# A change to a kernel

A Trainium2 kernel in Tile. Each change is traced through the code before it is run; then its result is given, and at the end why.

## The inputs

From the reference program:

~~~python
D_MODEL = 1024
BATCH = 1
SEQ = 512
DEPTH = 1
N_BRANCH = 4
MIX = D_MODEL // 4
ML_HEADS = 4
ML_DH = MIX // ML_HEADS
ML_CHUNK = 64
GLA_HEADS = 4
GLA_DH = MIX // GLA_HEADS
GLA_RANK = 16
GLA_TAU = 16.0
GLA_CHUNK = 16
CONF_WIDTH = 31
SC_WIDTH = 3
FFN_WIDTH = 3
FFN_HIDDEN = ((8 * D_MODEL // 3 + 255) // 256) * 256
EPS = 1e-6
IN_SPLITS = (
    ("ml_q", MIX), ("ml_k", MIX), ("ml_v", MIX), ("ml_o", MIX),
    ("ml_i", ML_HEADS), ("ml_f", ML_HEADS),
    ("gla_q", MIX), ("gla_k", MIX), ("gla_v", MIX), ("gla_r", MIX), ("gla_a", GLA_RANK),
    ("conf", 2 * MIX),
    ("sc", 3 * MIX),
    ("gate", N_BRANCH * D_MODEL),
)
IN_WIDTH = sum(w for _, w in IN_SPLITS)
POOL_WIDTH = D_MODEL // 2
POOL_GROUPS = 4
POOL_GROUP_DIM = POOL_WIDTH // POOL_GROUPS
POOL_WINDOWS = (2, 4, 8, 16)
N_HEADS = 8
HEAD_DIM = 64
ATTN_WIDTH = N_HEADS * HEAD_DIM
ROT_DIM = HEAD_DIM // 4
ROPE_THETA = 500000.0
IDX_HEADS = 8
IDX_DIM = 64
TOPK_MAX = 256
Q_BLOCK = 128
def setup_inputs(seed=0):
    out = dict(first_inputs(seed))
    for name, value in second_inputs(seed + 1).items():
        if name != "x":
            out[name + "_2"] = value
    return out
def setup_inputs(seed=0):
    import zlib
    import numpy as np
    out = dict(_drawn_inputs(seed))
    spreads = {}
    factors = {'tm_post_g': 3.066,
     'cm_post_g': 3.112,
     'ml_i_bias': 64.0,
     'ml_norm_g': 7.443,
     'gla_a_bias': 6.866,
     'gla_norm_g': 6.089,
     'conf_dw_b': 8.0,
     'conf_ln_g': 6.412,
     'conf_ln_b': 34.152,
     'conf_out_b': 25.09,
     'merge_gate_b': 8.0,
     'conv_b_2': 4.422,
     'norm_mix_g_2': 2.955,
     'norm_ffn_g_2': 3.384}
    for name, (base, spread) in spreads.items():
        noise = np.random.default_rng([zlib.crc32(name.encode()), seed]).standard_normal(out[name].shape)
        drawn = base * np.exp(spread * noise) if base else spread * noise
        out[name] = __import__('jax').numpy.asarray(drawn.astype(out[name].dtype))
    for name, factor in factors.items():
        out[name] = (out[name] * factor).astype(out[name].dtype)
    return out
~~~

## The kernel

This version passes the check below. Parts that the changes do not touch are left out, as marked.

~~~python
from contextlib import ExitStack
import numpy as np
import concourse.bass as bass
import concourse.tile as tile
from concourse import mybir
from concourse._compat import with_exitstack
F32 = mybir.dt.float32
F32R = mybir.dt.float32r
I32 = mybir.dt.int32
AF = mybir.ActivationFunctionType
ALU = mybir.AluOpType
AX = mybir.AxisListType
PSUM = bass.MemoryType.PSUM
S = 512
D = 1024
KT = D // 128
FF = 2816
KF = FF // 128
EPS = 1e-6
AHEAD = 400
HALVES = ((0, 256), (256, 512))
NEG = -1.0e30
FILL = -3.0e38
MARK = -3.4e38
VECS = [
    ("tm_pre_g", 8), ("tm_post_g", 8), ("cm_pre_g", 8), ("cm_post_g", 8), ("ada_b", 48), ("c", 8),
    ("if_bias", 1), ("ml_norm_g", 2), ("gla_a_bias", 2), ("gla_norm_g", 2),
    ("conf_dw_w", 62), ("conf_dw_b", 2), ("conf_ln_g", 2), ("conf_ln_b", 2), ("conf_out_b", 8),
    ("sc_dw_w", 6), ("merge_gate_b", 32), ("ffn_dw_w", 132),
    ("norm_mix_g_2", 8), ("pool_scale_2", 4), ("norm_ffn_g_2", 8), ("conv_w_2", 132), ("conv_b_2", 44),
]
VOFF = {}
_o = 0
for _n, _w in VECS:
    VOFF[_n] = _o
    _o += _w
VTOT = _o
VSTART = 88
MT1 = ["gq0", "gq1", "gk0", "gk1", "ifa", "ca0", "cg0", "ca1", "cg1", "gv0", "gv1",
       "mq0", "mq1", "mk0", "mk1", "mv0", "mv1", "gr0", "gr1", "mo0", "mo1",
       "sb0", "sc0", "sx0", "sb1", "sc1", "sx1"]
NST = 8
PP, P_Q, P_K, PV0, PV1, PG = 4, 3, 3, 8, 10, (0,0,0,0,0,12,12,12)
NF = 4
ADA_PE = (1,)
WSTEP = (1, 1, 1, 1, 1, 1, 1, 1)
XSTEP = (2, 2, 2, 2, 0, 0, 0, 0)
MT2 = ["ik", "iq0", "iq1", "iq2", "iq3", "p0", "p1", "p2", "p3", "v0", "v1", "v2", "v3",
       "q0", "q1", "q2", "q3", "k0", "k1", "k2", "k3"]
@with_exitstack
def block_kernel(ctx, tc, io, dbg=None):
    nc = tc.nc
    V, A, G, T = nc.vector, nc.scalar, nc.gpsimd, nc.tensor
    const = ctx.enter_context(tc.tile_pool(name="const", bufs=1))
    sm = ctx.enter_context(tc.tile_pool(name="sm", bufs=3))
    wr = ctx.enter_context(tc.tile_pool(name="wr", bufs=3))
    wh = ctx.enter_context(tc.tile_pool(name="wh", bufs=3))
    wl = ctx.enter_context(tc.tile_pool(name="wl", bufs=3))
    hp = ctx.enter_context(tc.tile_pool(name="hp", bufs=1))
    yp = ctx.enter_context(tc.tile_pool(name="yp", bufs=1))
    xp = ctx.enter_context(tc.tile_pool(name="xp", bufs=1))
    ps = ctx.enter_context(tc.tile_pool(name="ps", bufs=1, space=PSUM))
    PSB = {"acc": 3, "pa": 1, "pb": 1, "pc": 1, "tp": 2}
    def bank(tag):
        return ps.tile([128, 512], F32, tag=tag, name=tag, bufs=PSB[tag])
    vec = const.tile([128, VTOT], F32, name="vec")
    cst = const.tile([128, 129], F32, name="cst")
    ones = cst[:, 128:129]
    mod = const.tile([128, 48], F32, name="mod")
    gcols = const.tile([128, 4, 8], F32, name="gcols")
    G.memset(ones, 1.0)
    ident = cst[:, 0:128]
    def vcol(name, j):
        o = VOFF[name] + j
        return vec[:, o:o + 1]
    def vcols(name, n, j=0):
        o = VOFF[name] + j
        return vec[:, o:o + n]
    hmg, htap = vcols("merge_gate_b", 32), vcols("conf_dw_w", 62)
    hln_g, hln_b, hml_g, hgla_g = (vcols(n, 2) for n in ("conf_ln_g", "conf_ln_b", "ml_norm_g", "gla_norm_g"))
    def load_consts():
        nc.sync.dma_start(out=vec[:, VSTART:], in_=io["vec"][:, VSTART:])
        for t in (hmg, htap, hln_g, hln_b, hml_g, hgla_g):
            V.tensor_scalar(t, t, 0.5, None, op0=ALU.mult)
    def dump(name, ap):
        if dbg is not None and name in dbg:
            nc.sync.dma_start(out=dbg[name], in_=ap)
    floor = [0]
    def wraw(src, n=1024):
        raw = wr.tile([128, 1024], F32, tag="raw", name="raw")
        if src is not None:
            nc.sync.dma_start(out=raw[:, :n], in_=src)
        return raw[:, :n]
    def split(hi, lo, src):
        A.activation(hi, src, AF.Copy)
        V.tensor_sub(lo, src, hi.bitcast(F32))
    def wload(src, n=1024):
        with tc.high_priority(offset=max(1, min(AHEAD, tc.cur_priority - floor[0]))):
            raw = wraw(src, n)
            hi = wh.tile([128, 1024], F32R, tag="hi", name="hi")[:, :n]
            lo = wl.tile([128, 1024], F32R, tag="lo", name="lo")[:, :n]
            split(hi, lo, raw)
        return hi, lo
    def mm3(out, wh_, wl_, ah, al, start, stop):
        T.matmul(out, wh_, ah, start=start, stop=False)
        T.matmul(out, wh_, al, start=False, stop=False)
        T.matmul(out, wl_, ah, start=False, stop=stop)
    def gemm_w(acc, w, act, t0, t1, k0=0, k1=KT, last=KT):
        for k in range(k0, k1):
            sl = slice((k - k0) * 128, (k - k0 + 1) * 128)
            mm3(acc, w[0][:, sl], w[1][:, sl], act[0][:, k, t0:t1], act[1][:, k, t0:t1], k == 0, k == last - 1)
    def gemm(src, act):
        acc = bank("acc")
        gemm_w(acc, wload(src), act, 0, 512)
        return acc
    def gemm_t(srcs, act, out):
        kn = KT // len(srcs)
        n = 1024 // kn
        for i, src in enumerate(srcs):
            w = [t.rearrange("p (k n) -> p k n", n=n) for t in wload(src)]
            for b in range(4):
                t = slice(b * 128, (b + 1) * 128)
                for k in range(kn):
                    q = i * kn + k
                    ah, al = act[0][:, q, t], act[1][:, q, t]
                    for m, (a, x_) in enumerate(((ah, w[0]), (ah, w[1]), (al, w[0]))):
                        T.matmul(out[b], a, x_[:, k], start=(q == 0 and m == 0 and b * n % 512 == 0),
                                 stop=(q == KT - 1 and m == 2), skip_group_check=True)
    def hold(w, src):
        with tc.high_priority(offset=AHEAD):
            split(w[0], w[1], wraw(src))
        return w
    class Group:
        def __init__(self, srcs, slots, accs):
            n0 = len(srcs) - len(slots)
            self.accs = accs
            self.w = [wload(s) for s in srcs[:n0]]
            self.todo = list(zip(slots, srcs[n0:]))
            self.done = [[0, 0] for _ in srcs]
        def mm(self, m, k, half, act):
            t0, t1 = HALVES[half]
            sl = slice(k * 128, (k + 1) * 128)
            wh_, wl_ = self.w[m][0][:, sl], self.w[m][1][:, sl]
            a, ah, al = self.accs[m][:, t0:t1], act[0][:, k, t0:t1], act[1][:, k, t0:t1]
            for n, (w_, x_) in enumerate(((wh_, ah), (wh_, al), (wl_, ah))):
                T.matmul(a, w_, x_, start=(k == 0 and n == 0 and half == 0), stop=(k == KT - 1 and n == 2 and half == 1),
                         skip_group_check=True)
        def step(self, k, half, act, nlast=3):
            if self.todo:
                w, src = self.todo.pop(0)
                split(w[0], w[1], wraw(src))
                self.w.append(w)
            if half == 1 and KT - nlast <= k < KT - 1:
                return
            for m in range(len(self.w)):
                for q in range(self.done[m][half], k + 1):
                    self.mm(m, q, half, act)
                self.done[m][half] = k + 1
    def rsqrt(src, scale, n):
        s = sm.tile([128, 16], F32, tag="rs_s", name="rs_s")[:, :n]
        i = sm.tile([128, 16], I32, tag="rs_i", name="rs_i")[:, :n]
        y = sm.tile([128, 16], F32, tag="rs_y", name="rs_y")[:, :n]
        u = sm.tile([128, 16], F32, tag="rs_u", name="rs_u")[:, :n]
        V.tensor_scalar(s, src, scale, EPS, op0=ALU.mult, op1=ALU.add)
        V.tensor_scalar(i, s.bitcast(I32), 1, None, op0=ALU.logical_shift_right)
        V.tensor_scalar(y.bitcast(I32), i, -1, 0x5F3759DF, op0=ALU.mult, op1=ALU.add)
        if n <= 2:
            m = sm.tile([128, 2], F32, tag="rs_m", name="rs_m")[:, :n]
            V.tensor_scalar(m, src, -0.5 * scale, -0.5 * EPS, op0=ALU.mult, op1=ALU.add)
            for _ in range(3):
                for c in range(n):
                    yc, uc = y[:, c:c + 1], u[:, c:c + 1]
                    V.scalar_tensor_tensor(uc, yc, m[:, c:c + 1], yc, op0=ALU.mult, op1=ALU.mult)
                    V.scalar_tensor_tensor(yc, uc, 1.5, yc, op0=ALU.add, op1=ALU.mult)
            return y
        for _ in range(3):
            V.tensor_tensor(u, y, y, op=ALU.mult)
            V.scalar_tensor_tensor(u, u, -0.5, s, op0=ALU.mult, op1=ALU.mult)
            V.scalar_tensor_tensor(y, u, 1.5, y, op0=ALU.add, op1=ALU.mult)
        return y
    def colsum(out, parts, nb=4):
        for b in range(nb):
            for n, p in enumerate(parts):
                T.matmul(out[:, b:b + 1], p[:, b * 128:(b + 1) * 128], ones[:, 0:1], start=(n == 0),
                         stop=(n == len(parts) - 1))
    def rowcast(y, nb=4, rb=None):
        rb = bank("tp") if rb is None else rb
        for b in range(nb):
            T.transpose(rb[:, b * 128:(b + 1) * 128], y[:, b:b + 1].to_broadcast([128, 128]), ident)
        return rb
    def rowscale(parts, scale):
        pc = bank("tp")
        colsum(pc, parts)
        return rowcast(rsqrt(pc[:, 0:4], scale, 4))
    def accumulate(dst, x, tmp, first, **kw):
        A.activation(dst if first else tmp, x, AF.Square, **kw)
        if not first:
            V.tensor_tensor(dst, dst, tmp, op=ALU.add)
    def new_h():
        return (hp.tile([128, KT, 512], F32R, tag="hh", name="hh"),
                hp.tile([128, KT, 512], F32R, tag="hl", name="hl"))
    cb = const.tile([128, D], F32, name="cb")
    def ada(i):
        raw = wraw(io["ada"][i])
        V.scalar_tensor_tensor(raw, raw, 1.0, cb, op0=ALU.mult, op1=ALU.mult, accum_out=mod[:, i:i + 1])
        V.tensor_tensor(mod[:, i:i + 1], mod[:, i:i + 1], vcol("ada_b", i), op=ALU.add)
    def pre_gain(n, j, name):
        c = (8, 32)[n] + j
        V.scalar_tensor_tensor(gcols[:, 2 * n, j:j + 1], mod[:, c:c + 1], 1.0, vcol(name, j),
                               op0=ALU.add, op1=ALU.mult)
    def post_gain(n, j, name):
        c = (16, 40)[n] + j
        V.tensor_tensor(gcols[:, 2 * n + 1, j:j + 1], mod[:, c:c + 1], vcol(name, j), op=ALU.mult)
    class Post:
        def __init__(self, tmp, sums, x, y, gain):
            self.tmp, self.sums, self.x, self.y, self.gain = tmp, sums, x, y, gain
        def add(self, m, acc, t0=0, t1=512):
            n = t1 - t0
            s = [q[:, t0:t1] for q in self.sums]
            z, x, g = self.y[:, m, t0:t1], self.x[:, m, t0:t1], self.gain[:, m:m + 1]
            if m == 0:
                A.activation(s[0], acc, AF.Square)
# ... lines 223 to 236 left out
        def rows(self, t0, t1):
# ... lines 238 to 242 left out
            u = sm.tile([128, 4], F32, tag="pu", name="pu")[:, :nb]
# ... lines 244 to 254 left out
    s0 = const.tile([128, 4], F32, name="s0")
    half1 = ExitStack()
    sp4 = half1.enter_context(tc.tile_pool(name="sp4", bufs=4))
    def m4(name, dtype=F32):
        return sp4.tile([128, 1084], dtype, tag="m4", name=name)
    stage = ExitStack()
    qkp = stage.enter_context(tc.tile_pool(name="qkp", bufs=1))
    e3 = qkp.tile([128, 4, 2, 512], F32, tag="x3", name="e3")
    gq, gk = e3[:, 0], e3[:, 1]
    with tc.tile_pool(name="st", bufs=1) as st:
        def sraw(src):
            raw = st.tile([128, 1024], F32, tag="sraw", name="sraw", bufs=4)
            nc.sync.dma_start(out=raw, in_=src)
            return raw
        def ada_st(i):
            raw = sraw(io["ada"][i])
            V.scalar_tensor_tensor(raw, raw, 1.0, cb, op0=ALU.mult, op1=ALU.mult, accum_out=mod[:, i:i + 1])
        x0 = xp.tile([128, KT, 512], F32, tag="x", name="x0")
# ... lines 273 to 276 left out
        ccol = sm.tile([128, KT], F32, tag="ccol", name="ccol", bufs=1)
        A.activation(ccol, vcols("c", 8), AF.Silu)
        scb1 = sm.tile([128, KT], F32, tag="scb1", name="scb1", bufs=1)
        V.tensor_scalar(scb1, vcols("ada_b", 8, 8), 1.0, None, op0=ALU.add)
        wstf = [st.tile([128, NF, 1024], F32R, name=f"wst{n}") for n in range(2)]
        wst = [(wstf[0][:, m], wstf[1][:, m]) for m in range(NF)]
        wst += [(m4(f"whi{m}", F32R)[:, 0:1024], m4(f"wlo{m}", F32R)[:, 0:1024]) for m in range(NF, NST - 3)]
        accs = [bank(t) for t in ("acc", "acc", "acc", "pa", "pb", "pc", "tp")]
        done = [0] * NST
        ready = 0
        def steps(ms, act, j):
            for m in ms:
                for k in range(done[m], j + 1):
                    sl = slice(k * 128, (k + 1) * 128)
                    mm3(accs[m], wst[m][0][:, sl], wst[m][1][:, sl], act[0][:, k], act[1][:, k], k == 0, k == KT - 1)
                done[m] = j + 1
        ssx = st.tile([128, 512], F32, name="ssx")
        def xload(j):
            nc.sync.dma_start(out=x0[:, j], in_=io["xT"][:, j])
            sq = ssx if j == 0 else st.tile([128, 512], F32, tag="sq", name="sq", bufs=2)
            A.activation(sq, x0[:, j], AF.Square)
            if j:
                V.tensor_tensor(ssx, ssx, sq, op=ALU.add)
        nx = 0
        rx = None
        for j in range(KT):
# ... lines 303 to 318 left out
            if j not in (KT - 3, KT - 2):
                steps(range(min(ready, NF)), xg, j)
            if nx == KT and rx is None:
                pc = bank("tp")
                colsum(pc, [ssx])
# ... lines 324 to 326 left out
        for j in range(2):
            V.scalar_tensor_tensor(gq[:, j], accs[j], 0.125, rx, op0=ALU.mult, op1=ALU.mult)
        for j in range(2):
            V.tensor_tensor(gk[:, j], accs[2 + j], rx, op=ALU.mult)
        accs += [bank("acc") for _ in range(NST - 7)]
        load_consts()
        shp = bank("tp")
        for j in range(KT):
# ... lines 335 to 343 left out
            t = st.tile([128, 512], F32, tag="nt", name="nt", bufs=2)
# ... lines 345 to 349 left out
        shs = sm.tile([128, KT, 2], F32R, tag="sh", name="sh", bufs=1)
# ... lines 351 to 356 left out
        shr = st.tile([128, 512], F32, tag="nt", name="shr", bufs=2)[0:2]
# ... lines 358 to 361 left out
        shw = sm.tile([128, NF], F32, tag="shw", name="shw", bufs=1)
        V.tensor_reduce(shw, tp[:, 0:2 * NF].rearrange("p (m n) -> p m n", n=2), axis=AX.X, op=ALU.add)
        dump("h1", h[0].bitcast(F32))
    pend = dict(zip(MT1[NF:NST], accs[NF:]))
    floor[0] = tc.cur_priority
    with tc.tile_pool(name="p1", bufs=1) as p1:
        def t2(tag="tmp", bufs=3):
            return p1.tile([128, 512], F32, tag=tag, name=tag, bufs=bufs)
        def bo():
            return (p1.tile([128, 2, 512], F32R, tag="boh", name="boh", bufs=3),
                    p1.tile([128, 2, 512], F32R, tag="bol", name="bol", bufs=3))
        def acc_of(name):
            if name in pend:
                return pend.pop(name)
            return gemm(io["w1"][MT1.index(name)], h)
        def tok256(name):
            m = MT1.index(name + "0")
            out = [bank("acc").rearrange("p (b n) -> p b n", b=2) for _ in range(2)]
            gemm_t([io["w1"][m], io["w1"][m + 1]], h, [out[b // 2][:, b % 2] for b in range(4)])
            return out
        ifa = acc_of("ifa")
        rows = p1.tile([128, 4, 512], F32, tag="rows", name="rows")
# ... lines 384 to 398 left out
        e4 = p1.tile([128, 4, 2, 512], F32, tag="x4", name="e4")
        mq, mk, gv, go = (e4[:, n] for n in range(4))
        V.tensor_scalar(shw[:, 0:2], shw[:, 0:2], 0.125, None, op0=ALU.mult)
        u0 = m4("u0").rearrange("p (a b) -> p a b", a=2)
        G.memset(u0[:, :, 0:30], 0.0)
        cv = m4("cv")[:, 0:1024].rearrange("p (a b) -> p a b", a=2)
        for j in range(2):
            a = acc_of(f"ca{j}")
# ... lines 407 to 412 left out
        cx = p1.tile([128, 514], F32, name="cx")
        wa2 = p1.tile([128, 256], F32, name="wa2")
        nc.sync.dma_start(out=wa2[64:80], in_=io["gla_w_a2"])
        x1 = yp.tile([128, 4096], F32, tag="y", name="x1a")
        x2 = xp.tile([128, 4096], F32, tag="x", name="x2a")
# ... lines 418 to 431 left out
        fcol = p1.tile([128, 2, 16], F32, name="fcol")
# ... lines 433 to 462 left out
        def tokens(dst, src):
            tp = bank("tp")
            for b in range(4):
                T.transpose(tp[:, b * 128:(b + 1) * 128], src[:, b * 128:(b + 1) * 128], ident)
            A.activation(dst, tp.rearrange("p (b c) -> p b c", b=4) if dst.shape[1] == 4 else tp, AF.Copy)
# ... lines 468 to 474 left out
        for p in range(2):
# ... lines 476 to 500 left out
            for hh in range(2):
                r = slice(64 * hh, 64 * hh + 64)
                atp = bank(("pa", "pb")[hh])
                for b in range(4):
                    t = slice(b * 128, (b + 1) * 128)
                    T.matmul(atp[:, t], gk[r, p, t], gq[r, p, t])
                at = atz[hh]
                V.copy_predicated(at.rearrange("p b t -> p (b t)"), msk.bitcast(I32), atp)
                ats.append(at)
            o = bank("tp").rearrange("p (b c) -> p b c", b=4)
            for b in range(4):
                for hh in range(2):
                    T.matmul(o[:, b, hh * 64:hh * 64 + 64], ats[hh][:, b], gv[:, b, p * 128 + hh * 64:p * 128 + hh * 64 + 64],
                             start=(b == 0 and hh == 0), stop=False, skip_group_check=True)
                for c in range(4):
                    if b == 0 and c == 0:
                        continue
                    T.matmul(o[32 * c:32 * c + 32, b], gq[:, p, b * 128 + 32 * c:b * 128 + 32 * c + 32], sd[:, 4 * b + c],
                             start=False, stop=(b == 3 and c == 3), skip_group_check=True)
            sq = t2()
            A.activation(sq, o.rearrange("p b c -> p (b c)"), AF.Square)
            ss = sm.tile([128, 16], F32, tag="ss", name="ss")
# ... lines 523 to 534 left out
        mi = p1.tile([4, 4], F32, name="mi")
# ... lines 536 to 544 left out
        gs = p1.tile([4, 3], F32, name="gs")
# ... lines 546 to 562 left out
        dcol = p1.tile([128, 56], F32, name="dcol")
        A.activation(dcol[:, 0:40], tp[:, 0:40], AF.Copy)
        A.activation(dcol[:, 40:56], tp[:, 40:56], AF.Exp, scale=-1.0)
        mvt = m4("mv")[:, 0:1040]
        mv = mvt.rearrange("p (b h v) -> p b h v", b=4, h=4)
        G.memset(mv[:, :, :, 64:65], 1.0)
        for n, o in enumerate(tok256("mv")):
            A.activation(mv[:, 2 * n:2 * n + 2, :, 0:64], o.rearrange("p b (h v) -> p b h v", h=4), AF.Copy)
        num = m4("num")[:, 0:1040].rearrange("p (b h v) -> p b h v", b=4, h=4)
        joff = [0, 512, 896, 1152]
        for hd in range(4):
# ... lines 574 to 598 left out
        rd = sm.tile([128, 16], F32, tag="rd", name="rd")
# ... lines 600 to 605 left out
        ss = sm.tile([128, 16], F32, tag="ss", name="ss")
# ... lines 607 to 658 left out
        def conf_conv():
            for j in range(2):
                V.tensor_scalar(cv[:, j], u0[:, j, 0:512], htap[:, j:j + 1], vcol("conf_dw_b", j),
                                op0=ALU.mult, op1=ALU.add)
                for k in range(1, 31):
                    V.scalar_tensor_tensor(cv[:, j], u0[:, j, k:k + 512], htap[:, 2 * k + j:2 * k + j + 1], cv[:, j],
                                           op0=ALU.mult, op1=ALU.add)
# ... lines 666 to 687 left out
        ones256 = p1.tile([128, 128], F32, name="ones256")
        G.memset(ones256, 1.0 / 256.0)
        conf_conv()
        mrg = yp.tile([128, KT, 512], F32, tag="y", name="mrg")
# ... lines 692 to 694 left out
        for bi, b in enumerate(order):
            if bi == 3:
                mh = (p1.tile([128, KT, 512], F32R, tag="x4", name="mhh"),
                      qkp.tile([128, KT, 512], F32R, tag="x3", name="mhl"))
            yw = None
            for m in range(KT):
                if bi == 2 and m == 4:
                    br[2] = conf_norm()
                gt = gemm(io["wg"][b * KT + m], h)
# ... lines 704 to 731 left out
        x = xp.tile([128, KT, 512], F32, tag="x", name="x")
        for j in range(KT):
            nc.sync.dma_start(out=x[:, j], in_=io["xT"][:, j])
        y = yp.tile([128, KT, 512], F32, tag="y", name="y1")
        post = Post(t2, [t2("th", 3) for _ in range(3)], x, y, gcols[:, 1])
        NA = 4
# ... lines 738 to 740 left out
        for m in range(KT - NA, KT):
            if m == KT - NA:
                a = p1.tile([128, 2, 1024], F32R, tag="rows", name="hw")
# ... lines 744 to 757 left out
    def btmp():
        nbt[0] += 1
        return cb[:, nbt[0] % 4 * 256:nbt[0] % 4 * 256 + 256]
    def advance(x, y, r1, j, t0, t1):
        t = btmp()
        V.tensor_tensor(t, y[:, j, t0:t1], r1, op=ALU.mult)
        V.tensor_tensor(x[:, j, t0:t1], x[:, j, t0:t1], t, op=ALU.add)
    def normed(x, j, g, rb, sh, h, t0, t1):
        t = btmp()
        hi, lo = h[0][:, j, t0:t1], h[1][:, j, t0:t1]
        V.scalar_tensor_tensor(t, x[:, j, t0:t1], g, rb, op0=ALU.mult, op1=ALU.mult)
        if sh is None:
            split(hi, lo, t)
        else:
            A.activation(hi, t, AF.Identity, bias=sh)
            V.scalar_tensor_tensor(lo, t, sh, hi.bitcast(F32), op0=ALU.add, op1=ALU.subtract)
    ACC6 = ("acc", "acc", "acc", "pa", "pb", "pc")
    class Act:
        def __init__(self, make):
            self.make, self.tiles = make, {}
        def tile(self, n):
            if n not in self.tiles:
                self.tiles[n] = self.make(n)
            return self.tiles[n]
        def __getitem__(self, i):
            p, k, *t = i
            return self.tile(k // 2)[(p, k % 2, *t)]
    def ffn_act(pool, shared=()):
        def make(name):
            def f(n):
                if n in shared:
                    return m4(f"{name}{n}", F32R)[:, 0:1024].rearrange("p (k t) -> p k t", k=2)
                return pool.tile([128, 2, 512], F32R, name=f"{name}{n}")
            return f
        act = Act(make("act_h")), Act(make("act_l"))
        for a in act:
            for n in range(KF // 2):
                if n not in shared:
                    a.tile(n)
        return act
    def late(act, n):
        return [tuple(a.tile(m).rearrange("p k t -> p (k t)") for a in act) for m in range(8, 8 - n, -1)]
    def ffn_up(pool_t, up, act, h, first, taps, bias):
        for m in range(KF):
            e = []
            for s in range(2):
                i = s * KF + m
                acc = first[2 * m + s] if 2 * m + s < len(first) else gemm(up[2 * m + s], h)
                t = pool_t()
                if bias is None:
                    A.activation(t, acc, AF.Copy, scale=vcol(taps, 88 + i))
                else:
                    A.activation(t, acc, AF.Identity, scale=vcol(taps, 88 + i), bias=vcol(bias, i))
                V.scalar_tensor_tensor(t[:, 1:512], acc[:, 0:511], vcol(taps, 44 + i), t[:, 1:512],
                                       op0=ALU.mult, op1=ALU.add)
                V.scalar_tensor_tensor(t[:, 2:512], acc[:, 0:510], vcol(taps, i), t[:, 2:512],
                                       op0=ALU.mult, op1=ALU.add)
                e.append(t)
            A.activation(e[0], e[0], AF.Silu)
            V.tensor_tensor(e[0], e[0], e[1], op=ALU.mult)
            split(act[0][:, m], act[1][:, m], e[0])
    kcut = [(0, 8), (8, 16), (16, 22)]
    with tc.tile_pool(name="f1", bufs=1) as f1:
        def fe():
            return f1.tile([128, 512], F32, tag="ffe", name="ffe", bufs=5)
        act = ffn_act(f1, (9, 10))
        first = [bank(t) for t in ACC6]
        grp = Group([io["up1"][m] for m in range(6)], [(m4("g1h", F32R)[:, 0:1024], m4("g1l", F32R)[:, 0:1024]) for _ in range(2)] + late(act, 1), first)
        h = new_h()
        for n, (t0, t1) in enumerate(HALVES):
            for j in range(KT):
                advance(x, y, rbs[n][0], j, t0, t1)
                normed(x, j, gcols[:, 2, j:j + 1], rbs[n][1], mod[:, 24 + j:25 + j], h, t0, t1)
                grp.step(j, n, h)
        dump("x1", x)
        ffn_up(fe, io["up1"], act, h, first, "ffn_dw_w", None)
        y = yp.tile([128, KT, 512], F32, tag="y", name="y2")
        sums = [fe() for _ in range(3)]
        post = Post(fe, sums, x, y, gcols[:, 3])
        NB = 2
        def down(m, acc, t0, t1):
            for a, b in kcut:
                w = wload(io["dn1"][m][:, a * 128:b * 128], (b - a) * 128)
                gemm_w(acc, w, act, t0, t1, a, b, KF)
        for m in range(KT - NB):
            acc = bank("acc")
            down(m, acc, 0, 512)
            post.add(m, acc)
        rbs = []
        for t0, t1 in HALVES:
            for m in range(KT - NB, KT):
                acc = bank("acc")[:, 0:t1 - t0]
                down(m, acc, t0, t1)
                post.add(m, acc, t0, t1)
            rbs.append(post.rows(t0, t1))
        dump("y2", y)
    half1.close()
    with tc.tile_pool(name="p2", bufs=1) as p2:
        def t2(tag="tmp", bufs=4):
            return p2.tile([128, 512], F32, tag=tag, name=tag, bufs=bufs)
        cs = p2.tile([128, 2, 512], F32, tag="cs", name="cs")
        cos, sin = cs[:, 0], cs[:, 1]
        rc = p2.tile([128, 16], F32, name="rc")
        nc.sync.dma_start(out=cos, in_=io["cos"])
        nc.sync.dma_start(out=sin, in_=io["sin"])
        nc.sync.dma_start(out=rc, in_=io["rc"])
        sth = p2.tile([128, 4, 1024], F32R, tag="e1", name="sth")
        stl = p2.tile([128, 4, 1024], F32R, tag="e2", name="stl")
        first2 = [bank(t) for t in ACC6]
        grp = Group([io["w2"][m] for m in range(6)], [(sth[:, m], stl[:, m]) for m in range(3)], first2)
        h = new_h()
        for n, (t0, t1) in enumerate(HALVES):
            for j in range(KT):
                advance(x, y, rbs[n][0], j, t0, t1)
                normed(x, j, vcol("norm_mix_g_2", j), rbs[n][1], None, h, t0, t1)
                grp.step(j, n, h)
        dump("x2", x)
        e2 = p2.tile([128, 8, 512], F32, tag="e2", name="e2")
        vs = e2[:, 0:4]
        swap = list(range(8, 16)) + list(range(8)) + list(range(16, 32))
        def proj(name):
            m = MT2.index(name)
            return first2[m] if m < 6 else gemm(io["w2"][m], h)
        def rope(x, n=128):
            w = t2()
            V.stream_shuffle(w[:n], x, swap)
            V.tensor_tensor(x, x, cos[:n], op=ALU.mult)
            V.tensor_tensor(w[:n], w[:n], sin[:n], op=ALU.mult)
            V.tensor_tensor(x, x, w[:n], op=ALU.add)
        def stack(dst, x, e):
            r, r2 = slice(64 * e, 64 * e + 64), slice(64 - 64 * e, 128 - 64 * e)
            A.activation(dst[r], x[r], AF.Copy)
            V.tensor_sub(dst[r2], x[r], dst[r].bitcast(F32))
        ik = t2()
        iw = p2.tile([128, 512], F32, tag="iw", name="iw")
        acc = proj("ik")
        A.activation(iw[64:72], acc[64:72], AF.Copy)
        A.activation(ik[0:64], acc[0:64], AF.Copy)
        rope(ik[0:64], 64)
        ikk = p2.tile([128, 2, 512], F32R, tag="qa", name="ikk")
        for e in range(2):
            r = slice(64 * e, 64 * e + 64)
            A.activation(ikk[r, 0], ik[0:64], AF.Copy)
            V.tensor_sub(ikk[r, 1], ik[0:64], ikk[0:64, 0].bitcast(F32))
        tp = bank("tp")
        for b in range(1, 4):
            T.transpose(tp[:, 8 * b:8 * b + 8], iw[64:72, b * 128:(b + 1) * 128], ident[64:72, 64:72])
        wq = p2.tile([128, 32], F32, name="wq")
        A.activation(wq[:, 8:32], tp[:, 8:32], AF.Copy, scale=8.0 ** -0.5)
        iq = p2.tile([128, 8, 512], F32R, tag="e1", name="iq")
        for j in range(4):
            t = t2()
            A.activation(t, proj(f"iq{j}"), AF.Copy)
            rope(t)
            stack(iq[:, 2 * j], t, 0)
            stack(iq[:, 2 * j + 1], t, 1)
        moff = [0, 128, 384, 768]
        mb = p2.tile([128, 1280], F32, name="mb")
        G.memset(mb[:, 0:128], 0.0)
        G.affine_select(mb[:, 0:128], mb[:, 0:128], pattern=[[-1, 128]], base=0, channel_multiplier=1,
                        compare_op=ALU.is_ge, fill=NEG)
        bg = []
        def pump(n):
            for _ in range(min(n, len(bg))):
                bg.pop(0)()
        def topk_round(wk):
            m8 = sm.tile([128, 8], F32, tag="m8", name="m8")
            V.max(m8, wk)
            V.match_replace(wk, m8, wk, MARK)
        def score(b, hd):
            n = (b + 1) * 128
            wk = mb[:, moff[b]:moff[b] + n]
            r = slice(64 * (hd % 2), 64 * (hd % 2) + 64)
            t = slice(b * 128, (b + 1) * 128)
            sp = bank(("pa", "pb")[hd % 2])
            T.matmul(sp[:, :n], iq[:, hd, t], ikk[:, 0, :n], start=True, stop=False)
# ... lines 934 to 949 left out
        pw = p2.tile([128, 4, 128], F32, tag="iw", name="pw")
        nc.sync.dma_start(out=pw, in_=io["pw"])
        ub = p2.tile([128, 2, 528], F32, tag="ub", name="ub")
        G.memset(ub[:, :, 0:16], 0.0)
        mixl = p2.tile([128, 4, 512], F32R, tag="mixl", name="mixl")
        mixh = []
        def pool_w(g, d):
            pp = bank("tp")
            T.matmul(pp, pw[:, g], d)
            if g == 0:
                mixh.append(p2.tile([128, 4, 512], F32R, tag="iq", name="mixh"))
            A.activation(mixh[0][:, g], pp, AF.Copy, scale=vcol("pool_scale_2", g))
            V.scalar_tensor_tensor(mixl[:, g], pp, vcol("pool_scale_2", g), mixh[0][:, g].bitcast(F32),
                                   op0=ALU.mult, op1=ALU.subtract)
        todo = []
        for g in range(4):
            acc = proj(f"p{g}")
            if len(todo) > 1:
                todo.pop(0)()
            u = t2()
            A.activation(u, acc, AF.Copy)
# ... lines 971 to 983 left out
            V.scalar_tensor_tensor(sm_[:, w - 1:], sm_[:, w - 1:], 1.0 / w, u[:, w - 1:], op0=ALU.mult, op1=ALU.subtract)
            todo.append(lambda g=g, d=sm_: pool_w(g, d))
            pump(PP)
        vb = [bank(t) for t in ("acc", "acc", "pc", "tp")]
        m = MT2.index("v0")
        pump(PV0)
        gemm_t([io["w2"][m + n] for n in range(4)], h, vb)
        for b in range(4):
            A.activation(vs[:, b], vb[b], AF.Copy)
        for f in todo:
            f()
        pump(PV1)
        e1 = p2.tile([128, 2, 4, 512], F32, tag="e1", name="e1")
# ... lines 997 to 1003 left out
        mrg = yp.tile([128, KT, 512], F32, tag="y", name="mrg2")
        def gate(i):
            gt = gemm(io["wg2"][i], h)
            th = t2("th", 2)
            A.activation(th, gt, AF.Tanh, scale=0.5)
            return th
        def out4(src, m, w, b):
            if m % 2 == 0:
                w[0] = wload(src[m // 2])
            y = bank("acc")
            for k in range(4):
                o = ((m % 2) * 4 + k) * 128
                mm3(y, w[0][0][:, o:o + 128], w[0][1][:, o:o + 128], b[0][:, k], b[1][:, k], k == 0, k == 3)
            return y
        oh = p2.tile([128, 4, 512], F32R, tag="oh", name="oh")
        ol = p2.tile([128, 4, 512], F32R, tag="ol", name="ol")
        ob = {}
        def pair(j):
            if j % 2:
                qa = p2.tile([128, 2, 512], F32R, tag="qa", name="qa1")
                kl = p2.tile([128, 512], F32R, tag="iw", name="kl1")
            else:
                qa = p2.tile([128, 2, 528], F32R, tag="ub", name="qa0")
                kl = p2.tile([128, 512], F32R, tag="ik", name="kl0")
# ... lines 1028 to 1037 left out
        def head(b, j, e):
# ... lines 1039 to 1047 left out
            mn = sm.tile([128, 1], F32, tag="mn", name="mn")
            sm1 = sm.tile([128, 1], F32, tag="sm1", name="sm1")
            V.tensor_tensor_reduce(out=z, in0=sp[:, :n], in1=mb[:, moff[b]:moff[b] + n], op0=ALU.add, op1=ALU.min,
                                   scale=-0.125, scalar=3.0e38, accum_out=mn)
            A.activation(z, z, AF.Exp, scale=-1.0, bias=mn, accum_out=sm1)
            V.reciprocal(sm1, sm1)
            V.tensor_scalar(z, z, sm1, None, op0=ALU.mult)
            tp = bank("tp")
            for i in range(b + 1):
                T.transpose(tp[:, i * 128:(i + 1) * 128], z[:, i * 128:(i + 1) * 128], ident)
            pT = e2[:, 6 + e]
            A.activation(pT[:, :n], tp[:, :n], AF.Copy)
            for i in range(b + 1):
                T.matmul(o[r, t], vs[:, i, j * 128 + 64 * e:j * 128 + 64 * e + 64], pT[:, i * 128:(i + 1) * 128],
                         start=(i == 0), stop=(i == b))
            if b == 3 and e == 1:
                A.activation(oh[:, j], o, AF.Copy)
                V.tensor_sub(ol[:, j], o, oh[:, j].bitcast(F32))
        for j in range(4):
            bg.append(lambda j=j: pair(j))
            bg += [lambda b=b, j=j, e=e: head(b, j, e) for b in range(4) for e in range(2)]
        w = [None]
        for m in range(KT):
            th = gate(m)
            y = out4(io["wpp"], m, w, (mixh[0], mixl))
            V.scalar_tensor_tensor(mrg[:, m], th, 1.0, y, op0=ALU.add, op1=ALU.mult)
            pump(PG[m])
        pump(len(bg))
        dump("oh", oh.bitcast(F32))
        mh = (p2.tile([128, KT, 512], F32R, tag="e1", name="mh2"), p2.tile([128, KT, 512], F32R, tag="e2", name="ml2"))
        for m in range(KT):
            th = gate(KT + m)
            y = out4(io["wap"], m, w, (oh, ol))
            V.scalar_tensor_tensor(th, th, 1.0, y, op0=ALU.add, op1=ALU.mult)
            V.tensor_tensor(mrg[:, m], mrg[:, m], th, op=ALU.add)
            A.activation(mh[0][:, m], mrg[:, m], AF.Copy, scale=0.5)
            V.scalar_tensor_tensor(mh[1][:, m], mrg[:, m], 0.5, mh[0][:, m].bitcast(F32),
                                   op0=ALU.mult, op1=ALU.subtract)
        sx = p2.tile([128, 512], F32, tag="iw", name="sx")
        NC = 4
        def xadd(m, acc, t0, t1):
            xs = x[:, m, t0:t1]
            V.tensor_tensor(xs, xs, acc, op=ALU.add)
            sq = t2()[:, 0:t1 - t0]
            A.activation(sx if m == 0 else sq, xs, AF.Square)
            if m:
                V.tensor_tensor(sx[:, t0:t1], sx[:, t0:t1], sq, op=ALU.add)
        for m in range(KT - NC):
            xadd(m, gemm(io["wo2"][m], mh), 0, 512)
        hw = [p2.tile([128, 2, 1024], F32R, tag=t, name="hw" + t) for t in ("oh", "ol", "iq", "mixl")]
        held = [hold((hw[0][:, i], hw[1][:, i]) if i < 2 else (hw[2][:, i - 2], hw[3][:, i - 2]), io["wo2"][KT - NC + i])
                for i in range(NC)]
        rbs = []
        for t0, t1 in HALVES:
            for i in range(NC):
                acc = bank("acc")[:, 0:t1 - t0]
                gemm_w(acc, held[i], mh, t0, t1)
                xadd(KT - NC + i, acc, t0, t1)
            pc = bank("tp")
            colsum(pc, [sx[:, t0:t1]], 2)
            rbs.append(rowcast(rsqrt(pc[:, 0:2], 1.0 / D, 2), 2)[:, 0:256])
        dump("x3", x)
    with tc.tile_pool(name="f2", bufs=1) as f2:
        def fe():
            return f2.tile([128, 512], F32, tag="ffe", name="ffe", bufs=5)
        act = ffn_act(f2)
        first = [bank(t) for t in ACC6]
        grp = Group([io["up2"][m] for m in range(6)], late(act, 3), first)
        h = new_h()
        for n, (t0, t1) in enumerate(HALVES):
            for j in range(KT):
                normed(x, j, vcol("norm_ffn_g_2", j), rbs[n], None, h, t0, t1)
                grp.step(j, n, h)
        ffn_up(fe, io["up2"], act, h, first, "conv_w_2", "conv_b_2")
        gf = cb
        nc.sync.dma_start(out=gf, in_=io["gfin"].broadcast_to([128, D]))
        xt = yp.tile([128, 4, D], F32, tag="y", name="xt")
        for b in range(4):
            for jh in range(2):
                tp = bank("tp")
                for j in range(4):
                    T.transpose(tp[:, j * 128:(j + 1) * 128], x[:, jh * 4 + j, b * 128:(b + 1) * 128], ident)
                A.activation(xt[:, b, jh * 512:(jh + 1) * 512], tp, AF.Copy)
        LAST, HELD = 6, 4
        accs = [bank(t) for t in ("acc", "acc", "acc", "pa", "pb", "pc", "tp", "tp")]
        wts = {}
        lh, ll = new_h()
        lh = lh.rearrange("p a b -> p (a b)").rearrange("p (k n) -> p k n", k=HELD)
        ll = ll.rearrange("p a b -> p (a b)").rearrange("p (k n) -> p k n", k=HELD)
        def out_mm(k, b, n0, n1, hi, lo):
            t = slice(b * 128, (b + 1) * 128)
            o = accs[2 * b + n0 // 512][:, n0 % 512:n0 % 512 + n1 - n0]
            for i, (a, w) in enumerate(((0, hi), (0, lo), (1, hi))):
                T.matmul(o, act[a][:, k, t], w[:, n0:n1], start=(k == 0 and i == 0), stop=(k == KF - 1 and i == 2),
                         skip_group_check=True)
        for k in range(KF - LAST):
            hi, lo = wload(io["dn2"][k])
            for b in range(4):
                for nh in range(2):
                    out_mm(k, b, nh * 512, nh * 512 + 512, hi, lo)
        lw = [hold((lh[:, i], ll[:, i]), io["dn2"][KF - LAST + i]) for i in range(HELD)]
        lw += [wload(io["dn2"][k]) for k in range(KF - LAST + HELD, KF)]
        for b in range(4):
            ss = sm.tile([128, 4], F32, tag="fs", name="fs")
            for nh in range(2):
                n = slice(nh * 512, nh * 512 + 512)
                for i in range(LAST):
                    out_mm(KF - LAST + i, b, nh * 512, nh * 512 + 512, *lw[i])
                xs = xt[:, b, n]
                V.tensor_tensor(xs, xs, accs[2 * b + nh], op=ALU.add)
                sq = fe()
                A.activation(sq, xs, AF.Square, accum_out=ss[:, nh:nh + 1])
                if nh == 0:
                    V.tensor_tensor(xs, xs, gf[:, n], op=ALU.mult)
            V.tensor_tensor(ss[:, 0:1], ss[:, 0:1], ss[:, 1:2], op=ALU.add)
            r = rsqrt(ss[:, 0:1], 1.0 / D, 1)
            for nh in range(2):
                n = slice(nh * 512, nh * 512 + 512)
                if nh:
                    V.scalar_tensor_tensor(xt[:, b, n], xt[:, b, n], r, gf[:, n], op0=ALU.mult, op1=ALU.mult)
                else:
                    A.activation(xt[:, b, n], xt[:, b, n], AF.Copy, scale=r)
                nc.sync.dma_start(out=io["out"][b * 128:(b + 1) * 128, n], in_=xt[:, b, n])
def _tiles(w):
    k, m = w.shape
    return np.ascontiguousarray(w.reshape(k // 128, 128, m // 128, 128).transpose(2, 1, 0, 3)).reshape(m // 128, 128, k)
def _cols(v):
    v = np.asarray(v)
    return v.reshape(-1, 128).T
def _wide(w):
    n = w.shape[1]
    kn = 1024 // n
    return w.reshape(KT // kn, kn, 128, n).transpose(0, 2, 1, 3).reshape(KT // kn, 128, 1024)
def host_arrays(i):
# ... lines 1182 to 1219 left out
    def up(w):
        t = _tiles(w)
        return np.ascontiguousarray(t.reshape(2, KF, 128, D).transpose(1, 0, 2, 3).reshape(2 * KF, 128, D))
    a["up1"] = up(i["ffn_w_up"][0])
    a["dn1"] = _tiles(i["ffn_w_down"][0])
    v = np.zeros((128, VTOT), f)
    def put(n, t):
        v[:, VOFF[n]:VOFF[n] + t.shape[1]] = t
# ... lines 1228 to 1239 left out
    for n in MT2:
# ... lines 1241 to 1246 left out
        cols.append(t)
    a["w2"] = _tiles(np.concatenate(cols, 1))
    m = MT2.index("v0")
    a["w2"][m:m + 4] = _wide(w[:, 1536:2048])
    a["wg2"] = _tiles(w[:, 2632:])
    def four(w):
        return np.ascontiguousarray(w.reshape(4, 128, 4, 2, 128).transpose(2, 1, 3, 0, 4)).reshape(4, 128, 1024)
    a["wpp"] = four(i["w_pool_proj_2"][0])
    a["wap"] = four(i["w_attn_proj_2"][0])
    a["wo2"] = _tiles(i["w_out_2"][0])
    a["up2"] = up(i["w_up_2"][0])
    a["dn2"] = np.ascontiguousarray(i["w_down_2"][0]).reshape(KF, 128, D)
    a["pw"] = np.ascontiguousarray(i["pool_w_2"][0].transpose(1, 0, 2))
# ... lines 1260 to 1262 left out
    a["gmask"] = np.ascontiguousarray(np.tile(((s_ // 32 == t_ // 32) & (s_ <= t_)).astype(f), (1, 4)))
    half = 8
    inv = (1.0 / (f(500000.0) ** (np.arange(half, dtype=f) * f(2.0) / f(16)))).astype(f)
    ang = np.arange(S, dtype=f)[None, :] * inv[:, None]
    cos, sin = np.ones((128, S), f), np.zeros((128, S), f)
# ... lines 1268 to 1274 left out
def kernel(**inputs):
# ... lines 1276 to 1278 left out
    arrays, io = {}, {}
    for name, a in host_arrays(inputs).items():
        arrays[f"in_{name}_dram"] = a
        io[name] = nc.dram_tensor(f"in_{name}_dram", a.shape, mybir.dt.from_np(a.dtype), kind="ExternalInput").ap()
    io["out"] = nc.dram_tensor("out_0_dram", (S, D), F32, kind="ExternalOutput").ap()
# ... lines 1284 to 1288 left out
~~~

## The check

Each version is built for the chip and then run in the instruction-level simulator with its race detector on. The run must end, and the outputs must be finite and agree with the reference within bounds. A version can fail by a data race, a semaphore race, a deadlock, NaN or inf, wrong values, a read of memory that it has not written, or a refusal by the build. The simulator fills memory that was never written with NaN and refuses most reads of bytes that still belong to an earlier tile. Tile gives a tile its slot at its first write; tiles of one tag take their slots in the order in which the code first writes them, while other ready work may be reordered; a deadlock over slots is found when the kernel is built.

## Change 1, to the kernel above

~~~diff
--- before.py
+++ after.py
@@ -40,6 +40,9 @@
        "mq0", "mq1", "mk0", "mk1", "mv0", "mv1", "gr0", "gr1", "mo0", "mo1",
        "sb0", "sc0", "sx0", "sb1", "sc1", "sx1"]
 NST = 8
+AT1 = (0, 0, 9)
+AT2 = (0, 1, 2)
+AT3 = (0, 1, 2)
 PP, P_Q, P_K, PV0, PV1, PG = 4, 3, 3, 8, 10, (0,0,0,0,0,12,12,12)
 NF = 4
 ADA_PE = (1,)
@@ -131,8 +134,9 @@
             split(w[0], w[1], wraw(src))
         return w
     class Group:
-        def __init__(self, srcs, slots, accs):
+        def __init__(self, srcs, slots, accs, at):
             n0 = len(srcs) - len(slots)
+            self.at = list(at)
             self.accs = accs
             self.w = [wload(s) for s in srcs[:n0]]
             self.todo = list(zip(slots, srcs[n0:]))
@@ -146,7 +150,8 @@
                 T.matmul(a, w_, x_, start=(k == 0 and n == 0 and half == 0), stop=(k == KT - 1 and n == 2 and half == 1),
                          skip_group_check=True)
         def step(self, k, half, act, nlast=3):
-            if self.todo:
+            while self.at and self.at[0] <= half * KT + k:
+                self.at.pop(0)
                 w, src = self.todo.pop(0)
                 split(w[0], w[1], wraw(src))
                 self.w.append(w)
@@ -822,7 +827,7 @@
             return f1.tile([128, 512], F32, tag="ffe", name="ffe", bufs=5)
         act = ffn_act(f1, (9, 10))
         first = [bank(t) for t in ACC6]
-        grp = Group([io["up1"][m] for m in range(6)], [(m4("g1h", F32R)[:, 0:1024], m4("g1l", F32R)[:, 0:1024]) for _ in range(2)] + late(act, 1), first)
+        grp = Group([io["up1"][m] for m in range(6)], [(m4("g1h", F32R)[:, 0:1024], m4("g1l", F32R)[:, 0:1024]) for _ in range(2)] + late(act, 1), first, AT1)
         h = new_h()
         for n, (t0, t1) in enumerate(HALVES):
             for j in range(KT):
@@ -864,7 +869,7 @@
         sth = p2.tile([128, 4, 1024], F32R, tag="e1", name="sth")
         stl = p2.tile([128, 4, 1024], F32R, tag="e2", name="stl")
         first2 = [bank(t) for t in ACC6]
-        grp = Group([io["w2"][m] for m in range(6)], [(sth[:, m], stl[:, m]) for m in range(3)], first2)
+        grp = Group([io["w2"][m] for m in range(6)], [(sth[:, m], stl[:, m]) for m in range(3)], first2, AT2)
         h = new_h()
         for n, (t0, t1) in enumerate(HALVES):
             for j in range(KT):
@@ -1112,7 +1117,7 @@
             return f2.tile([128, 512], F32, tag="ffe", name="ffe", bufs=5)
         act = ffn_act(f2)
         first = [bank(t) for t in ACC6]
-        grp = Group([io["up2"][m] for m in range(6)], late(act, 3), first)
+        grp = Group([io["up2"][m] for m in range(6)], late(act, 3), first, AT3)
         h = new_h()
         for n, (t0, t1) in enumerate(HALVES):
             for j in range(KT):
~~~

### Trace

**Step 1. The diff, hunk by hunk.**
- Hunk 1 adds the module constants `AT1 = (0, 0, 9)`, `AT2 = (0, 1, 2)` and `AT3 = (0, 1, 2)`. They touch no memory.
- Hunk 2 gives `Group.__init__` a fourth argument and stores `self.at = list(at)`.
- Hunk 3 replaces `if self.todo:` in `step` with `while self.at and self.at[0] <= half * KT + k:` plus a pop of `self.at`. It moves the weight loads (tags `raw` and `m4`, and the `act` tiles) and the point at which a column joins `self.w`.
- Hunk 4 passes `AT1` to the `up1` group. Its banks are `first`, with tags acc, acc, acc, pa, pb, pc.
- Hunk 5 passes `AT2` to the `w2` group, which uses `first2`, `sth` and `stl`.
- Hunk 6 passes `AT3` to the `up2` group, with slots from `late(act, 3)`.

**Step 2. Do the counts of entries, slots and sources agree?** Each group has 6 sources and 3 slots. The `up1` slots are two `m4` pairs plus `late(act, 1)`, the `w2` slots are `range(3)`, and the `up2` slots are `late(act, 3)`. So `n0 = 6 - 3 = 3`, three loads happen in the constructor, and `todo` has length 3. Each AT tuple also has length 3. `self.todo.pop(0)` therefore runs exactly three times and never on an empty list. All three call sites pass the new argument, so there is no Python error.

**Step 3. Groups 2 and 3: does the load schedule move?** The old code popped one slot at each of the first three calls, (half 0, k = 0, 1, 2). The trip index `half * KT + k` is 0, 1, 2 there. With `(0, 1, 2)`, trip 0 pops the 0 and stops because 1 > 0. Trip 1 pops the 1, and trip 2 pops the 2. The instruction stream is the same as before for these two groups.

**Step 4. Group 1, trip 0: are two loads in one step safe for the slots?** At index 0 the `while` pops both zeros. Sources 3 and 4 are loaded with `split(w[0], w[1], wraw(src))`, into g1h, g1l, g1h, g1l. That is four tiles of tag `m4`, whose pool has `bufs=4`. First writes keep the order hi, lo, hi, lo. The `raw` tag has 3 buffers, and the fourth and fifth raw tiles wait for the readers of the first and second, which are the `split` instructions of earlier loads. Those wait on nothing later, so no cycle forms. The two `m4` pairs were already loaded on trips 0 and 1, so only the distance changes. After trip 0, `self.w` has 5 entries.

**Step 5. Group 1, trips 1 to 8.** `self.at` is `[9]`. At trip 1, 9 <= 1 is false. At trip 7 (half 0, k = 7), 9 <= 7 is false. At trip 8 (half 1, k = 0), 9 <= 8 is false. Throughout half 0 the loop `for m in range(len(self.w)):` covers m = 0 to 4 only. For m = 3 and m = 4, `done[m][0]` goes 1, 2, ... up to 8, so their first half is complete. For m = 5, `self.done[5]` stays `[0, 0]`.

**Step 6. Group 1, trip 9.** Here half = 1 and k = 1, so 9 <= 9 holds. Source 5 is split into the `act` tiles numbered 8, and `self.w` grows to 6. The test for an early return is `half == 1 and 5 <= k < 7`, which is false at k = 1. For m = 5 the code runs `for q in range(self.done[m][half], k + 1):` with `half` = 1, so q = 0, 1. Each call is `self.mm(5, q, 1, act)`, with `t0, t1 = HALVES[1]` = (256, 512). Then `done[5][1] = 2`.

**Step 7. Question: does any later call catch up half 0 for column 5?** The catch-up range uses only `self.done[m][half]` for the `half` argument of that call. The driving loop is `for n, (t0, t1) in enumerate(HALVES):` outside `for j in range(KT):`, so after trip 7 every call has half = 1. Trips 10 to 12 (k = 2 to 4) add q = 2, 3, 4. Trips 13 and 14 return early. Trip 15 (k = 7) adds q = 5, 6, 7 with `stop` set on the last matmul. `self.done[5][0]` is 0 at the end. No other printed line calls `mm`, and nothing in `ffn_up` supplies the missing product for `first[5]`. Columns 0:256 of `accs[5]` receive no matmul at all: 8 k-tiles times 3 matmuls are absent.

**Step 8. The start flag of that bank.** `start=(k == 0 and n == 0 and half == 0)` is true only in half 0. For m = 5 no matmul with `start` is issued, so the `pc` bank's written bits are not cleared for this tile. The Trainium skill's PSUM page says that a matmul without the first-flag adds where the bit is set and overwrites where it is clear, and that the bits persist in physical PSUM. Earlier `pc` tiles have been written by matmuls (the first `steps` loop uses `accs[5]` = `pc`). Columns 256:512 may therefore also add onto an earlier tile's contents, depending on the bit state left behind.

**Step 9. Who reads columns 0:256?** `ffn_up` takes `first[2 * m + s] if 2 * m + s < len(first)`. For m = 2, s = 1 that is `first[5]`. Then `A.activation(t, acc, AF.Copy, scale=vcol(taps, 88 + i))` reads all 512 columns of `acc`, and `V.scalar_tensor_tensor(... acc[:, 0:511] ...)` reads 511 of them. `first[5]` is a new `bank("pc")` tile whose only writes are to columns 256:512. The 1024 bytes per partition of columns 0:256 still belong to the previous `pc` tile, since the tag has one buffer and was used earlier. The simulator refuses a read of such bytes.

**Step 10. Could the other places fail earlier?** The act tile 8 slots are written by `split` at trip 9, read by the group's matmuls up to trip 15, and rewritten by `ffn_up` at m = 16, 17; Tile orders those accesses. `act` tiles other than 9 and 10 are created up front, so the slot exists. No new operand form appears, and no space grows. Groups 2 and 3 run after group 1 and are unchanged by Step 3.

**Step 11. Weighing.** The absent half-0 products for column 5 follow from printed loop bounds, so they occur on every schedule. Wrong numbers would be the consequence on silicon, but under this check the accesses touch bytes that this `pc` tile never wrote, either in the accumulating matmuls of half 1 or at the latest in the activation on `first[5]`. The forecast is that the version stops on a read of memory that still holds another tile's data, ahead of any comparison of outputs.

Verdict before the run: it reads memory that it has not written, or goes out of bounds (chance of passing: 2 in 100).

### Result

The version read memory that it had not written, or went out of bounds.

~~~text
RuntimeError: Attempt to read data for psum tensor pc_4188 (id: 164) accessed memory that's potentially conflicting with
  - pc_2881 (line 68, id: 116)
~~~

## Trying a fix

Step 7 found it: column 5 never gets its half-0 products. `pc_4188` is `first[5]`, whose columns 0:256 still belong to `pc_2881` (id 116, line 68, `bank`). `step` must supply every missing earlier half; this keeps the 9 in `AT1`.

~~~diff
--- before.py
+++ after.py
@@ -159,7 +159,9 @@
                 return
             for m in range(len(self.w)):
-                for q in range(self.done[m][half], k + 1):
-                    self.mm(m, q, half, act)
-                self.done[m][half] = k + 1
+                for hf in range(half + 1):
+                    end = k + 1 if hf == half else KT
+                    for q in range(self.done[m][hf], end):
+                        self.mm(m, q, hf, act)
+                    self.done[m][hf] = end
     def rsqrt(src, scale, n):
         s = sm.tile([128, 16], F32, tag="rs_s", name="rs_s")[:, :n]
~~~

At trip 9 column 5 now issues its 24 half-0 matmuls, led by the one with `start`, then q = 0 and 1 of half 1. All 512 columns are written and the bank's bits are cleared first. Columns loaded in half 0 have `done[m][0]` = 8, so nothing repeats. No tile is added. The remaining risk is a slot or timing fault that the late load into tile 8 of `act` brings, which looks small. Chance of passing: 94 in 100.

The patched version passed the check.

The run confirms that issuing the missing half before half 1 removes the refusal and that the outputs agree; the patched version was not run on a chip. The patch cures the fault: the absent products are now computed. The change stays whole, including the 9 in `AT1`. With the 9 kept, column 5's half-0 work is not spread over trips: 24 matmuls are issued together at trip 9. `AT2` and `AT3` end inside half 0 and need no mending.

## Why change 1 failed

A column of a split accumulation needs the products of every half, with the start flag on the first. Both follow from `step` and `mm`. Before the change, `if self.todo:` took the three late sources at k = 0, 1, 2 of half 0, so the catch-up by `half` alone was enough.

A chip would be harmed (not run): the product is missing whatever the checker does, and old data may be added where bits are set.

The trace in hindsight. The forecast was right. Step 7 decided it, and Step 9 carries it to a reader. Trips 0, 9 and 15, and 8 k-tiles times 3 matmuls, hold when recounted. Step 8's parenthesis rests on lines left out: the printed call `steps(range(min(ready, NF)), xg, j)` reaches m = 0 to 3 at most. Step 10 reasons wrongly that tile 8 of `act` has its slot because it is created up front: a tile gets its slot at its first write, here the `split` of trip 9. The verdict does not rest on this. The result settles that the checker objects before any comparison of values; it does not settle which of Step 11's two candidates, the half-1 matmuls or the activation, made the refused read. The patched version's pass fits either.

To carry over. When a change delays the point at which a column joins a split accumulation, check that its catch-up covers every half already passed, including the one that carries the start flag.
